# A change to a kernel

A Trainium2 kernel in raw Bass for eight cores. Each change is traced through the code before it is run; then its result is given, and at the end why.

## The inputs

From the reference program:

~~~python
D_MODEL = 1024
BATCH = 1
SEQ = 512
DEPTH = 1
HEAD_DIM = 64
ATTN_SCALE = HEAD_DIM ** -0.5
NSA_HEADS = 8
NSA_KV = 2
NSA_REP = NSA_HEADS // NSA_KV
NSA_WIDTH = NSA_HEADS * HEAD_DIM
CMP_LEN = 32
CMP_STRIDE = 16
CMP_HIDDEN = 256
SEL_LEN = 64
SEL_TOPN = 8
NSA_WINDOW = 512
SWA_HEADS = 8
SWA_KV = 2
SWA_REP = SWA_HEADS // SWA_KV
SWA_WIDTH = SWA_HEADS * HEAD_DIM
SWA_WINDOW = 128
Q_BLOCK = 128
D_FF = 2816
FFN_RES = 0.5
RMS_EPS = 1e-6
NEG_INF = -1e30
SEL_BONUS = 1e4
IN_SIZES = (NSA_WIDTH, 2 * NSA_KV * HEAD_DIM, 2 * NSA_KV * HEAD_DIM, 2 * NSA_KV * HEAD_DIM,
            3 * NSA_HEADS, SWA_WIDTH, 2 * SWA_KV * HEAD_DIM, 2 * D_MODEL)
IN_WIDTH = NSA_WIDTH + 6 * NSA_KV * HEAD_DIM + 3 * NSA_HEADS + SWA_WIDTH + 2 * SWA_KV * HEAD_DIM + 2 * D_MODEL
kernel_name = "hybrid_nsa_swa_sink_macaron_adaln"
_drawn_inputs = setup_inputs
def setup_inputs(seed: int = 0) -> dict:
    key = jax.random.key(seed)
    ks = jax.random.split(key, 25)
    L, D = DEPTH, D_MODEL
    def nrm(k, shape, scale):
        return jax.random.normal(k, shape, jnp.float32) * scale
    return {
        "x": nrm(ks[0], (BATCH, SEQ, D), 1.0),
        "c": nrm(ks[1], (BATCH, D), 1.0),
        "w_ada": nrm(ks[2], (L, D, 9 * D), D ** -0.5),
        "b_ada": nrm(ks[3], (L, 9 * D), 0.01),
        "g_ffn1": 1.0 + nrm(ks[4], (L, D), 0.02),
        "w1_gate": nrm(ks[5], (L, D, D_FF), D ** -0.5),
        "w1_up": nrm(ks[6], (L, D, D_FF), D ** -0.5),
        "w1_down": nrm(ks[7], (L, D_FF, D), D_FF ** -0.5),
        "g_mix": 1.0 + nrm(ks[8], (L, D), 0.02),
        "w_in": nrm(ks[9], (L, D, IN_WIDTH), D ** -0.5),
        "cmp_pos_k": nrm(ks[10], (L, CMP_LEN, HEAD_DIM), 0.1),
        "cmp_w1_k": nrm(ks[11], (L, CMP_LEN, HEAD_DIM, CMP_HIDDEN), (CMP_LEN * HEAD_DIM) ** -0.5),
        "cmp_w2_k": nrm(ks[12], (L, CMP_HIDDEN, HEAD_DIM), CMP_HIDDEN ** -0.5),
        "cmp_pos_v": nrm(ks[13], (L, CMP_LEN, HEAD_DIM), 0.1),
        "cmp_w1_v": nrm(ks[14], (L, CMP_LEN, HEAD_DIM, CMP_HIDDEN), (CMP_LEN * HEAD_DIM) ** -0.5),
        "cmp_w2_v": nrm(ks[15], (L, CMP_HIDDEN, HEAD_DIM), CMP_HIDDEN ** -0.5),
        "sinks": nrm(ks[16], (L, SWA_KV, SWA_REP), 1.0),
        "w_up_a": nrm(ks[17], (L, NSA_WIDTH, D), NSA_WIDTH ** -0.5),
        "w_up_b": nrm(ks[18], (L, SWA_WIDTH, D), SWA_WIDTH ** -0.5),
        "w_out": nrm(ks[19], (L, D, D), D ** -0.5),
        "g_ffn2": 1.0 + nrm(ks[20], (L, D), 0.02),
        "w2_gate": nrm(ks[21], (L, D, D_FF), D ** -0.5),
        "w2_up": nrm(ks[22], (L, D, D_FF), D ** -0.5),
        "w2_down": nrm(ks[23], (L, D_FF, D), D_FF ** -0.5),
        "g_final": 1.0 + nrm(ks[24], (D,), 0.02),
    }
def setup_inputs(seed=0):
    import zlib
    import numpy as np
    out = dict(_drawn_inputs(seed))
    spreads = {}
    factors = {'b_ada': 4.536,
     'g_ffn1': 6.8,
     'g_mix': 7.871,
     'cmp_pos_k': 8.0,
     'cmp_pos_v': 33.032,
     'g_ffn2': 7.691,
     'g_final': 8.091,
     'sinks': 8.0}
    for name, (base, spread) in spreads.items():
        noise = np.random.default_rng([zlib.crc32(name.encode()), seed]).standard_normal(out[name].shape)
        drawn = base * np.exp(spread * noise) if base else spread * noise
        out[name] = __import__('jax').numpy.asarray(drawn.astype(out[name].dtype))
    for name, factor in factors.items():
        out[name] = (out[name] * factor).astype(out[name].dtype)
    return out
~~~

## The kernel

This version passes the check below. Parts that the changes do not touch are left out, as marked.

~~~python
import math
from contextlib import ExitStack
import numpy as np
import concourse.bass as bass
from concourse import mybir
F32 = mybir.dt.float32
F32R = mybir.dt.float32r
I32 = mybir.dt.int32
ALU = mybir.AluOpType
ACT = mybir.ActivationFunctionType
AX = mybir.AxisListType
CORES = 8
P = 128
D = 1024
DT = D // P
T = 512
QT = T // P
# ... lines 18 to 20 left out
FT = FF // P
GROUPS = FT // 2
DH = 64
HEADS = 8
# ... lines 25 to 27 left out
CMP_LEN, CMP_STRIDE = 32, 16
NCB = T // CMP_STRIDE
# ... lines 30 to 36 left out
HALF = D // 2
X_TILES = 2
HT = T // 2
V_G, V_SLOPE, V_SINK, V_FLAG = 72, 104, 108, 112
V_END = 113
B_ALL, B_SWA, B_CMP = 0, T, T + 2 * P
# ... lines 43 to 51 stand in the diff
CHUNKS = -(-FF // CH)
chunk_width = lambda c: min(CH, FF - c * CH)
SLOT = 2048
# ... lines 55 to 64 left out
STREAM = Q + [n for both in zip(CW1["k"], CW1["v"]) for n in both] + GM[0] + GM[1] + UP[0] + UP[1] + OUT + GU[0]
# ... lines 66 to 77 left out
def counter():
    n = [0]
    def step(by=1):
# ... lines 81 to 83 left out
def split_terms(hi_a, lo_a, hi_b, lo_b):
    return ((hi_a, hi_b), (lo_a, hi_b), (hi_a, lo_b))
def allocate(nc, ctx):
# ... lines 87 to 89 left out
    def at(name, shape, dt, kb):
        return nc.alloc_sbuf_tensor_at(name, shape, dt, offset=base + int(kb * 1024))
# ... lines 92 to 96 left out
    k.at, k.sem = at, sem
    k.bank = [ctx.enter_context(nc.psum_tensor(f"bank{i}", [P, 512], F32)) for i in range(8)]
    k.hT = at("hT", [P, DT, T], F32, 0)
    k.uh = at("u_hi", [P, DT, T], F32R, 16)
    k.ul = at("u_lo", [P, DT, T], F32R, 32)
    k.vec = at("vec", [P, V_END], F32, 48)
    k.mod_raw = at("mod_raw", [P, 72], F32, 48.5)
    k.mod = at("mod", [P, 72], F32, 48.875)
    k.gain = at("gain", [P, 3, DT], F32, 49.25)
    k.gate = at("gate", [P, 3, DT], F32, 49.375)
    k.stat = at("stat", [P, 4, QT], F32, 49.5)
    k.rstd = at("rstd", [P, QT], F32, 49.5625)
    k.ones = at("ones", [P, 1], F32, 49.625)
    k.half = at("minus_half_mean", [P, 1], F32, 50.125)
    k.warm = at("table_warmer", [P, 1], F32, 49.6875)
# ... lines 112 to 117 left out
    k.idF = at("identF", [P, P], F32, 50.5)
    k.cw2 = at("cmp_w2", [P, 2, 2, DH], F32, 51)
    k.cpos = at("cmp_pos", [P, 2, CMP_LEN // 2], F32, 52)
    k.wgn = at("w_nsa_gates", [P, DT, 3 * HEADS], F32, 52.25)
    k.tab = at("distance_tables", [P, B_END], F32, 53.25)
    def parts(name, shape, raw_kb, hi_kb):
# ... lines 124 to 131 stand in the diff
    k.sil = at("f1_sil", [P, 2, T], F32, 122)
# ... lines 133 to 139 stand in the diff
    k.vraw = at("v_w_raw", [P, DT, 3 * P], F32, 170)
    k.vlo = at("v_w_lo", [P, DT, 3 * P], F32R, 170)
# ... lines 142 to 148 stand in the diff
            "kb": at("kT_sliding", [P, 2 * P], F32, 4)}
    k.v = at("values", [P, QT, 3, P], F32, 5)
    k.blk = at("cmp_blocks", [P, 2, CMP_LEN // 2, KV, NCB], F32, 142)
# ... lines 152 to 166 left out
    k.sq = at("own_squares", [P, DT, OWN], F32, 16)
    k.xn = at("own_xn", [P, DT, OWN], F32, 18)
# ... lines 169 to 176 left out
def norm_buffers(k, n, sq, total, xn, u32, ss, bc):
    s, at = Record(), k.at
    s.sq = at(f"sq{n}", [P, 4, T], F32, sq)
    s.sum = at(f"sq_sum{n}", [P, T], F32, total)
    s.xn = [at(f"xn{n}_{j}", [P, T], F32, kb) for j, kb in enumerate(xn)]
    s.u32 = [at(f"u32_{n}_{j}", [P, T], F32, kb) for j, kb in enumerate(u32)]
    s.s_sq, s.s_sum, s.s_sqmm, s.s_chain = (k.sem(f"n{n}_{x}") for x in ("sq", "sum", "sqmm", "chain"))
    s.s_rstd, s.s_bc, s.s_xn = (k.sem(f"n{n}_{x}") for x in ("rstd", "bc", "xn"))
    s.s_uh, s.s_u32, s.s_ul = (k.sem(f"n{n}_{x}") for x in ("uh", "u32", "ul"))
    s.ss, s.bc = [k.bank[i] for i in ss], [k.bank[i] for i in bc]
    return s
def tokens_of(half):
    return slice(0, T) if half is None else slice(half * HT, (half + 1) * HT)
def norm_scalar_square(k, s, act, t, half=None):
    if t >= 4:
        act.wait_ge(s.s_sum, (half or 0) * (DT - 2) + max(1, t - 4))
    cols = tokens_of(half)
    k.nc.scalar.activation(s.sq[:, t % 4, cols], k.hT[:, t, cols], ACT.Square).then_inc(s.s_sq, 1)
def norm_sum(k, s, eng, builder, t, half=None):
    eng.wait_ge(s.s_sq, (half or 0) * DT + t + 1)
    if t > 1 or half:
        eng.wait_ge(s.s_sum, (half or 0) * (DT - 2) + t - 1)
    cols = tokens_of(half)
    builder.tensor_tensor(s.sum[:, cols], s.sq[:, 0, cols] if t == 1 else s.sum[:, cols], s.sq[:, t % 4, cols],
                          ALU.add).then_inc(s.s_sum, 1)
def norm_tensor_sums(k, s, pe, half=None):
    cols, h = tokens_of(half), half or 0
    for first, squares in ((True, s.sum[:, cols]), (False, s.sq[:, (DT - 1) % 4, cols])):
# ... lines 205 to 212 left out
def norm_tensor_broadcast(k, s, pe, half=None):
    cols, h = tokens_of(half), half or 0
    pe.wait_ge(s.s_rstd, h + 1)
    for q in range((cols.stop - cols.start) // P):
        rstd = k.rstd[:, cols.start // P + q:cols.start // P + q + 1]
        mm = k.nc.tensor.matmul(s.bc[h][:, q * P:(q + 1) * P], rstd.to_broadcast([P, P]), k.idF[:, :],
                                start=True, stop=True)
    mm.then_inc(s.s_bc, 1)
def vector_rsqrt(k, dve, chain, total, rstd, done, before=0):
    parts, cols = rstd.shape
    v, i, half, y = (k.stat[0:parts, j, 0:cols] for j in range(4))
    V = k.nc.vector
# ... lines 225 to 235 left out
    for step in range(3):
# ... lines 237 to 245 left out
def norm_xn(k, s, eng, builder, rms, t, half=None):
    if t >= 3:
        eng.wait_ge(s.s_u32, (half or 0) * DT + t - 2)
    cols = tokens_of(half)
    builder.tensor_tensor(s.xn[t % 3][:, cols], k.hT[:, t, cols], rms, ALU.mult).then_inc(s.s_xn, 1)
def norm_low(k, s, eng, builder, t, half=None):
    eng.wait_ge(s.s_u32, (half or 0) * DT + t + 1)
    cols = tokens_of(half)
    builder.tensor_tensor(k.ul[:, t, cols], s.u32[t % 3][:, cols], k.uh[:, t, cols].bitcast(F32), ALU.subtract)\
        .then_inc(s.s_ul, 1)
def norm_scalar_modulate(k, s, act, A, B, t, half=None):
    cols, h = tokens_of(half), half or 0
    act.wait_ge(s.s_xn, h * DT + t + 1)
    k.nc.scalar.activation(k.uh[:, t, cols], s.xn[t % 3][:, cols], ACT.Identity, bias=B[:, t:t + 1],
                           scale=A[:, t:t + 1]).then_inc(s.s_uh, 1)
    if t >= 3:
        act.wait_ge(s.s_ul, h * DT + t - 2)
    k.nc.scalar.activation(s.u32[t % 3][:, cols], s.xn[t % 3][:, cols], ACT.Identity, bias=B[:, t:t + 1],
                           scale=A[:, t:t + 1]).then_inc(s.s_u32, 1)
def split_hi(k, act, hi, raw, done):
    k.nc.scalar.activation(hi, raw, ACT.Copy).then_inc(done, 1)
def split_lo(builder, lo, raw, hi, done):
    builder.tensor_tensor(lo, raw, hi.bitcast(F32), ALU.subtract).then_inc(done, 1)
def build(nc, a):
    with ExitStack() as ctx:
# ... lines 271 to 282 stand in the diff
        s_gate, s_up, s_sil = pair("gate"), pair("up"), pair("silu")
        s_hid, s_hid_hi, s_hid_lo = pair("hid"), pair("hid_hi"), pair("hid_lo")
        s_raw_dn = pair("dn_in")
        s_dn_hi, s_dn_lo, s_dn_mm, s_bank = S("f1_dn_hi"), S("f1_dn_lo"), S("f1_down"), S("f1_down_bank_free")
        s_kv_in, s_k_hi, s_k_lo, s_v_hi, s_v_lo = S("kv_w_in"), S("k_w_hi"), S("k_w_lo"), S("v_w_hi"), S("v_w_lo")
        s_slot = [S(f"slot_in{j}") for j in range(SLOTS)]
        s_used = S("slot_used")
        s_k, s_k_out, s_v, s_v_out = S("k_projected"), S("k_copied"), S("v_projected"), S("v_copied")
# ... lines 291 to 325 left out
            pe.wait_ge(s_slot[PLACE[i]], 16 * loads)
        GLAST = GROUPS - 1
# ... lines 328 to 348 stand in the diff
                order.append((b, p))
                turned[b, p] = len(order)
# ... lines 351 to 359 left out
        def scores_bank(b, p):
# ... lines 361 to 364 left out
            return bank[g if b == "kb" else 2 + g][:, pr * w:(pr + 1) * w]
        with nc.Block() as block:
# ... lines 367 to 421 stand in the diff
                    if g == 2:
# ... lines 423 to 429 stand in the diff
                    elif g == 4:
# ... lines 431 to 438 stand in the diff
                        sp.wait_ge(s_used, FREED_BY[i])
                    elif j == 0:
                        sp.wait_ge(s_up[1], GROUPS)
                    elif j == 2:
                        sp.wait_ge(s_dn_mm, DT * GLAST)
# ... lines 444 to 452 left out
                    elif j == 12:
                        sp.wait_ge(s_k, KTS)
                        sp.wait_ge(s_v, QT)
                    sp.dma_start(k.slot[j][:, :], a.stream[i]).then_inc(s_slot[j], 16)
                sp.wait_ge(s_h3, 3)
                sp.dma_start(a.out.rearrange("(t p) n -> p t n", p=P), k.out[:, :, :]).then_inc(s_store, 16)
                sp.wait_ge(s_store, 16)
# ... lines 460 to 475 stand in the diff
                    norm_sum(k, n2, pool, G, t, 1)
                pool.wait_ge(s_bank, DT * GROUPS + DT)
                G.tensor_copy(k.ho[:, :, :], k.hT[:, :, OWN0:T]).then_inc(s_ho, 1)
                for t in range(DT):
                    pool.wait_ge(n2.s_u32, DT + t + 1)
                    G.tensor_copy(k.uo[:, t], n2.u32[t % 3][:, OWN0:T]).then_inc(s_uo, 1)
                wide = lambda x: x.unsqueeze(2).to_broadcast([P, DT, OWN])
                pool.wait_ge(s_h2, 2)
                G.tensor_tensor(k.hg[:, :, :], k.ho[:, :, :], wide(k.gain[:, 2]), ALU.mult).then_inc(n3.s_u, 1)
                pool.wait_ge(s_h3, 2)
                G.tensor_tensor(k.hg[:, :, :], k.ho[:, :, :], wide(k.vec[:, V_G + 3 * DT:V_G + 4 * DT]), ALU.mult)\
                    .then_inc(n4.s_u, 1)
            @block.scalar
# ... lines 489 to 506 stand in the diff
                        act.wait_ge(s_raw_dn[s], (g + 1) * 16)
                        split_hi(k, act, hi[:, s], raw[:, s], s_dn_hi)
                def silu(g, s):
                    act.wait_ge(s_gate[s], g + 1)
                    if g >= 1:
                        act.wait_ge(s_hid[s], g)
                    A.activation(k.sil[:, s], gu_bank(g, s, 0)[:, :], ACT.Silu).then_inc(s_sil[s], 1)
# ... lines 514 to 545 stand in the diff
                act.wait_ge(s_ada_used, len(ADA_ORDER))
                split_hi(k, act, k.vhi[:, :, :], k.vraw[:, :, :], s_v_hi)
                def square2(half, t):
                    act.wait_ge(s_bank, DT * (GLAST + half) + t + 1)
# ... lines 550 to 621 left out
                exps("kb")
# ... lines 623 to 643 left out
                def own_squares(o, h_done):
                    for h in range(2):
                        act.wait_ge(h_done, h + 1)
                        tiles = slice(h * QT, (h + 1) * QT)
# ... lines 648 to 650 left out
                for c in range(CHUNKS):
# ... lines 652 to 658 left out
                    A.activation(k.hidT2[:, c % 2, 0:n].rearrange("p f i -> p (f i)"), bank[4 + c % 2][:, 0:n * OWN],
                                 ACT.Copy).then_inc(s_hT2_out, 1)
                rows_out(STREAM[-1], s_d2_out)
                own_squares(n4, s_h3)
            @block.vector
# ... lines 664 to 689 stand in the diff
                def hidden(g, s):
                    dve.wait_ge(s_sil[s], g + 1)
                    dve.wait_ge(s_up[s], g + 1)
                    V.tensor_tensor(k.hid[:, s], k.sil[:, s], gu_bank(g, s, 1)[:, :], ALU.mult)\
                        .then_inc(s_hid[s], 1)
                def hidden_lo(g, s):
                    dve.wait_ge(s_hid_hi[s], g + 1)
                    x = g % 2 * 2 + s
                    V.tensor_tensor(k.hidl[:, x], k.hid[:, s], k.hidh[:, x].bitcast(F32), ALU.subtract)\
                        .then_inc(s_hid_lo[s], 1)
                def add_down(g, m):
                    dve.wait_ge(s_dn_mm, g * DT + m + 1)
# ... lines 702 to 758 stand in the diff
                            dve.wait_ge(s_k_hi, i + 1)
                            split_lo(V, k.klo[:, i], k.kraw[:, i], k.khi[:, i], s_k_lo)
                        dve.wait_ge(s_ada_used, len(ADA_ORDER))
                        V.tensor_tensor(k.mod[:, 3 * DT:], k.mod_raw[:, 3 * DT:], k.vec[:, 3 * DT:9 * DT], ALU.add)\
                            .then_inc(s_mod, 1)
                        dve.wait_ge(s_mod, 3)
# ... lines 765 to 915 left out
                for h in range(2):
                    tiles = slice(h * QT, (h + 1) * QT)
# ... lines 918 to 933 left out
            def _(pe):
                M = nc.tensor.matmul
                def gate_up(g, s, kts, parts=(0, 1)):
                    _, hi, lo = gu_parts(g, s)
                    for part in parts:
                        out = gu_bank(g, s, part)[:, :]
                        for kt in kts:
                            for j, (w, x) in enumerate(split_terms(hi[:, part, kt], lo[:, part, kt],
                                                                   k.uh[:, kt], k.ul[:, kt])):
                                mm = M(out, w, x, start=(kt == 0 and j == 0), stop=(kt == DT - 1 and j == 2))
# ... lines 944 to 958 stand in the diff
                            for j, (l, r) in enumerate(split_terms(hi[:, s, w], lo[:, s, w], k.hidh[:, x], k.hidl[:, x])):
                                mm = M(bank[4 + m % 4][:, :], l, r, start=(s == 0 and j == 0), stop=(s == 1 and j == 2))
                        mm.then_inc(s_dn_mm, 1)
                def down_last(half, m):
                    _, hi, lo = k.dn_last
# ... lines 964 to 970 left out
                    elif u >= len(LAST_BANKS):
                        pe.wait_ge(s_bank, GLAST * DT + u - len(LAST_BANKS) + 1)
                    for s in range(2):
                        x = GLAST % 2 * 2 + s
                        for j, (l, r) in enumerate(split_terms(hi[:, s, w], lo[:, s, w], k.hidh[:, x, cols],
                                                               k.hidl[:, x, cols])):
# ... lines 977 to 1004 stand in the diff
                for m in range(DT):
                    if m == 2:
# ... lines 1007 to 1043 left out
                def both_halves(out, x, w, n, first, last):
                    for h in range(2):
                        mm = M(out[h * OWN:(h + 1) * OWN, 0:n], x, w[:, h * n:(h + 1) * n], start=first, stop=last,
                               skip_group_check=True)
# ... lines 1048 to 1247 left out
    return np.concatenate([every, slide, cmp_], axis=1).astype(np.float32), (t >= CMP_LEN - 1).astype(np.float32)
def kernel(**inputs):
# ... lines 1250 to 1254 left out
    at = {"qn": 0, "kc": 512, "vc": 640, "ks": 768, "vs": 896, "kw": 1024, "vw": 1152, "gn": 1280, "qs": 1304,
          "kb": 1816, "vb": 1944, "ga": 2072, "gb": 2072 + D}
    tiles = lambda w: w.reshape(-1, P, w.shape[-1])
    part = lambda name, n: w_in[:, at[name]:at[name] + n]
# ... lines 1259 to 1267 left out
    put(Q, tiles(np.concatenate([part("qn", HEADS * DH)[:, head_order], part("qs", HEADS * DH)[:, head_order]],
                                axis=1)))
# ... lines 1270 to 1277 left out
    gate_order = (np.arange(2)[:, None, None] * 3 + np.arange(3)[None, :, None]
                  + np.arange(PAIRS)[None, None, :] * 6).reshape(-1)
    by_output = lambda w: w.reshape(DT, P, FT, P).transpose(2, 1, 0, 3)
# ... lines 1281 to 1287 stand in the diff
        wgn=tiles(part("gn", 3 * HEADS)[:, gate_order]).transpose(1, 0, 2),
        cw2=np.stack([x[n][0].reshape(2, P, DH).transpose(1, 0, 2) for n in ("cmp_w2_k", "cmp_w2_v")], axis=1),
        cpos=np.stack([x[n][0].reshape(CMP_LEN // 2, P).T for n in ("cmp_pos_k", "cmp_pos_v")], axis=1),
        stream=np.stack([blocks[n] for n in STREAM]), ident=np.eye(P, dtype=np.float32))
    shared = {n: np.ascontiguousarray(v) for n, v in shared.items()}
    vec = [cols(x["b_ada"][0])] + [cols(x[n].reshape(D)) for n in ("g_ffn1", "g_mix", "g_ffn2", "g_final")]
    vec += [halves(np.asarray(SLOPES, np.float32)), halves(x["sinks"].reshape(HEADS))]
    cores = []
# ... lines 1296 to 1309 stand in the diff
    r = run(nc, [{f"in_{n}": v for n, v in core.items()} for core in cores], core_ids=list(range(CORES)))
    return np.concatenate([np.ascontiguousarray(r.results[core]["out_T"].T) for core in range(CORES)], axis=0)[None]
~~~

## The check

Each version is built for the chip and then run in the instruction-level simulator with its race detector on. The run must end, and the outputs must be finite and agree with the reference within bounds. A version can fail by a data race, a semaphore race, a deadlock, NaN or inf, wrong values, a read of memory that it has not written, or a refusal by the build. The simulator fills memory that was never written with NaN and refuses most reads of bytes that still belong to an earlier tile.

## Change 1, to the kernel above

~~~diff
--- before.py
+++ after.py
@@ -43,9 +43,14 @@
 B_END = B_CMP + NCB
 ADA_ORDER = [c * DT + t for t in range(DT) for c in (0, 1)] + list(range(2 * DT, 9 * DT))
 ADA_RING = 4
-ADA_FIRST = 16
-ADA_EXTRA = 8
+ADA_EXTRA = 4
+ADA_BUFS = ADA_RING + ADA_EXTRA
+ADA_GATE = 3 * DT
 ADA_PER_GROUP = 6
+FIRST = 4
+FIRST_W = FIRST * 2 * P
+SLICES = 5
+WARM = 12
 K_TILES = ["kc", "vc", "ks", "kw", "kb"]
 KTS = len(K_TILES)
 CH = 512
@@ -124,8 +129,9 @@
         return (at(f"f1_raw_{name}", shape, F32, raw_kb), at(f"f1_hi_{name}", shape, F32R, hi_kb),
                 at(f"f1_lo_{name}", shape, F32R, raw_kb))
     k.gu = parts("gu", [P, 2, 2, DT, P], 58, 74)
-    k.gu_early = [parts(f"gu_early{s}", [P, 2, DT, P], kb, kb + 8) for s, kb in enumerate((150, 182))]
+    k.first = parts("first", [P, SLICES, FIRST, 2, P], 150, 170)
     k.dn = parts("dn", [P, 2, D], 90, 98)
+    k.dn_early = parts("dn_early", [P, 2, D], 150, 158)
     k.dn_last = parts("dn_last", [P, 2, D], 58, 66)
     k.hidh = at("f1_hid_hi", [P, 4, T], F32R, 106)
     k.hidl = at("f1_hid_lo", [P, 4, T], F32R, 114)
@@ -133,7 +139,9 @@
     k.hid = at("f1_hid", [P, 2, T], F32, 126)
     k.ada = at("ada_ring", [P, ADA_RING, D], F32, 130)
     k.cbc = at("c_broadcast", [P, D], F32, 146)
-    k.ada_extra = [at(f"ada_extra{j}", [P, D], F32, kb) for j, kb in enumerate((166, 170, 174, 178, 118, 122, 126, 198))]
+    k.ada_extra = [at(f"ada_extra{j}", [P, D], F32, kb) for j, kb in enumerate((190, 194, 198, 202))]
+    k.c_row = at("c_row", [1, D], F32, 112)
+    k.ones_row = at("ones_row", [1, P], F32, 116)
     k.kraw = at("k_w_raw", [P, KTS, DT, P], F32, 150)
     k.klo = at("k_w_lo", [P, KTS, DT, P], F32R, 150)
     k.khi = at("k_w_hi", [P, KTS, DT, P], F32R, 182)
@@ -142,7 +150,8 @@
     k.vhi = at("v_w_hi", [P, DT, 3 * P], F32R, 130)
     k.uo = at("u_own", [P, DT, OWN], F32, 202)
     k.ho = at("h_own", [P, DT, OWN], F32, 204)
-    k.norm1 = norm_buffers(k, 1, sq=90, total=98, xn=(106, 108, 110), u32=(112, 114, 116), ss=(4,), bc=(5,))
+    k.sq1 = at("sq1", [P, 4, T], F32, 90)
+    k.y1 = [at(f"y1_{j}", [P, T], F32, kb) for j, kb in enumerate((106, 108, 110))]
     k.rms1 = at("rms1_broadcast", [P, T], F32, 100)
     k.norm2 = norm_buffers(k, 2, sq=142, total=122, xn=(124, 126, 128), u32=(110, 112, 118), ss=(2, 6), bc=(3, 7))
     k.kT = {"ks": at("kT_selected", [P, T], F32, 0), "kw": at("kT_window", [P, T], F32, 2),
@@ -271,12 +280,18 @@
         k = allocate(nc, ctx)
         S = k.sem
         bank = k.bank
-        n1, n2 = k.norm1, k.norm2
+        n2 = k.norm2
         s_vec, s_c, s_consts, s_idf, s_ones = S("vec_in"), S("c_in"), S("consts_in"), S("identity_in"), S("ones_set")
         s_x = [S(f"x_in{part}") for part in range(DT // X_TILES)]
         s_csil = S("c_silu")
-        s_ada_raw = [S(f"ada_in{j}") for j in range(ADA_RING + ADA_EXTRA)]
+        s_ada_raw = [S(f"ada_in{j}") for j in range(ADA_BUFS)]
         s_ada_used, s_rms1 = S("ada_used"), S("rms1_copied")
+        s_c_spread = S("c_spread")
+        s_sq1, s_ss1, s_chain1, s_rstd1, s_bc1 = (S(f"n1_{x}") for x in ("sq", "sums", "chain", "rstd", "bc"))
+        s_y1, s_uh1, s_ul1 = (S(f"n1_{x}") for x in ("y", "uh", "ul"))
+        s_slice_in = [S(f"first_in{j}") for j in range(SLICES)]
+        s_slice_hi, s_slice_lo, s_step = S("first_hi"), S("first_lo"), S("first_step")
+        bank_ss1, bank_bc1 = bank[7], bank[6]
         s_mod1, s_mod = S("mod1_ready"), S("mod_ready")
         pair = lambda name: [S(f"f1_{name}{s}") for s in range(2)]
         s_raw_gu, s_gu_hi, s_gu_lo = pair("gu_in"), pair("gu_hi"), pair("gu_lo")
@@ -328,21 +343,19 @@
         row_halves = [slice(h * HALF // 2, (h + 1) * HALF // 2) for h in range(2)]
         LAST_BANKS = (4, 5, 6, 7, 0, 1)
         V_BANK = (2, 3, 7, 5)
-        early = ADA_FIRST + 4
-        ada_of_group = [[early], list(range(early + 1, 3 * DT))]
-        ada_of_group += [list(range(i, i + ADA_PER_GROUP)) for i in range(3 * DT, len(ADA_ORDER), ADA_PER_GROUP)]
+        ada_of_group = [[], [], list(range(ADA_GATE, ADA_GATE + ADA_PER_GROUP))]
+        ada_of_group += [list(range(i, i + ADA_PER_GROUP))
+                         for i in range(ADA_GATE + ADA_PER_GROUP, len(ADA_ORDER), ADA_PER_GROUP)]
         ada_of_group += [[] for _ in range(GROUPS - len(ada_of_group))]
-        def ada_buffer(i):
-            first = ADA_RING + ADA_EXTRA
-            j = i if i < first else (i - first) % ADA_RING
-            return j, 1 + (i - first) // ADA_RING if i >= first else 0
         def ada_weights(i):
-            j, _ = ada_buffer(i)
+            j = i % ADA_BUFS
             return k.ada[:, j] if j < ADA_RING else k.ada_extra[j - ADA_RING][:, :]
         def gu_parts(g, s):
-            return [x[:, :] for x in k.gu_early[s]] if g == 1 else [x[:, s] for x in k.gu]
+            return [x[:, s] for x in k.gu]
+        def dn_parts(g):
+            return k.dn_last if g == GLAST else k.dn_early if g == 1 else k.dn
         def gu_bank(g, s, part):
-            return bank[6 + part if (g, s) == (1, 0) else part * 2 + s]
+            return bank[(4 if g == 1 else 0) + part * 2 + s]
         turned, order = {}, []
         for b in BR:
             for p in range(PAIRS):
@@ -367,55 +380,53 @@
             @block.sync
             def _(sp):
                 def load_ada(i):
-                    j, before = ada_buffer(i)
-                    if before:
-                        last = max(x for x in range(i) if ada_buffer(x)[0] == j)
-                        sp.wait_ge(s_ada_used, last + 1)
-                    sp.dma_start(ada_weights(i), a.w_ada[ADA_ORDER[i]]).then_inc(s_ada_raw[j], 16)
+                    if i >= ADA_BUFS:
+                        sp.wait_ge(s_ada_used, i - ADA_BUFS + 1)
+                    sp.dma_start(ada_weights(i), a.w_ada[ADA_ORDER[i]]).then_inc(s_ada_raw[i % ADA_BUFS], 16)
+                def load_slice(kt):
+                    if kt >= SLICES:
+                        sp.wait_ge(s_step, kt - SLICES + 1)
+                    sp.dma_start(k.first[0][:, kt % SLICES].rearrange("p f c n -> p (f c n)"), a.gu_first[kt])\
+                        .then_inc(s_slice_in[kt % SLICES], 16)
                 def load_gu(g, s):
-                    if g == 1:
-                        sp.wait_ge(s_gu_lo[s], 1)
-                    elif g == 2:
-                        sp.wait_ge(s_up[s], 1)
-                        sp.wait_ge(s_gu_lo[s], 2)
-                    elif g >= 1:
+                    if g >= 3:
                         sp.wait_ge(s_up[s], g)
-                    sp.dma_start(gu_parts(g, s)[0], a.gu1[g * 2 + s]).then_inc(s_raw_gu[s], 16)
+                    sp.dma_start(gu_parts(g, s)[0], a.gu1[g * 2 + s - FIRST]).then_inc(s_raw_gu[s], 16)
                 def load_dn(g):
-                    last = g == GLAST
-                    if last:
+                    if g == GLAST:
                         sp.wait_ge(s_up[0], GROUPS)
                         sp.wait_ge(s_dn_hi, 2 * g)
-                    elif g >= 1:
+                    elif g == 0:
+                        sp.wait_ge(s_ss1, DT)
+                    elif g == 1:
+                        sp.wait_ge(s_up[1], 2)
+                    elif g == 2:
+                        sp.wait_ge(s_dn_mm, DT)
+                    else:
                         sp.wait_ge(s_dn_mm, DT * g)
                     for s in range(2):
-                        sp.dma_start((k.dn_last if last else k.dn)[0][:, s], a.dn1[g * 2 + s])\
-                            .then_inc(s_raw_dn[s], 16)
-                sp.dma_start(k.vec[:, :], a.vec).then_inc(s_vec, 16)
-                xT = a.xT.rearrange("(t p) n -> p t n", p=P)
+                        sp.dma_start(dn_parts(g)[0][:, s], a.dn1[g * 2 + s]).then_inc(s_raw_dn[s], 16)
+                sp.dma_start(k.c_row[:, :], a.c).then_inc(s_c, 16)
                 for part in range(DT // X_TILES):
                     tiles = slice(part * X_TILES, (part + 1) * X_TILES)
-                    sp.dma_start(k.hT[:, tiles], xT[:, tiles]).then_inc(s_x[part], 16)
-                sp.dma_start(k.cbc[:, :], a.c.to_broadcast([P, D])).then_inc(s_c, 16)
-                load_gu(0, 0)
-                load_ada(0)
-                load_ada(1)
-                load_gu(0, 1)
-                for i in range(2, ADA_FIRST):
-                    if i == 6:
-                        load_gu(1, 0)
+                    sp.dma_start(k.hT[:, tiles], a.xT[:, tiles]).then_inc(s_x[part], 16)
+                sp.dma_start(k.vec[:, :], a.vec).then_inc(s_vec, 16)
+                for kt in range(DT):
+                    load_ada(2 * kt)
+                    load_ada(2 * kt + 1)
+                    load_slice(kt)
+                load_gu(2, 0)
+                load_gu(2, 1)
+                load_dn(0)
+                for i in range(2 * DT, ADA_GATE):
                     load_ada(i)
-                load_gu(1, 1)
-                for i in range(ADA_FIRST, 3 * DT):
-                    if i == ADA_FIRST + 4:
-                        load_dn(0)
-                    load_ada(i)
-                load_gu(2, 0)
-                for g in range(GROUPS):
-                    pieces = [i + ADA_RING for i in ada_of_group[g] if 3 * DT <= i + ADA_RING < len(ADA_ORDER)]
+                load_dn(1)
+                for g in range(2, GROUPS):
+                    first = ADA_GATE if g == 2 else ADA_GATE + ADA_BUFS + (g - 3) * ADA_PER_GROUP
+                    pieces = [i for i in range(first, ADA_GATE + ADA_BUFS + (g - 2) * ADA_PER_GROUP) if i < len(ADA_ORDER)]
                     for i in pieces[:3]:
                         load_ada(i)
-                    if 2 <= g < GLAST:
+                    if g < GLAST:
                         load_gu(g + 1, 0)
                     for i in pieces[3:]:
                         load_ada(i)
@@ -423,7 +434,7 @@
                         for dst, src in ((k.cw2[:, :, :, :], a.cw2), (k.cpos[:, :, :], a.cpos),
                                          (k.wgn[:, :, :], a.wgn), (k.tab[:, :], a.tab)):
                             sp.dma_start(dst, src).then_inc(s_consts, 16)
-                    if 1 <= g < GLAST:
+                    if g < GLAST:
                         load_gu(g + 1, 1)
                     if g == 3:
                         sp.dma_start(k.kraw[:, 0:2], a.wk[:, 0:2]).then_inc(s_kv_in, 16)
@@ -431,8 +442,7 @@
                         sp.dma_start(k.kraw[:, 2:], a.wk[:, 2:]).then_inc(s_kv_in, 16)
                     elif g == 5:
                         sp.dma_start(k.vraw[:, :, :], a.wv).then_inc(s_kv_in, 16)
-                    if g >= 1:
-                        load_dn(g)
+                    load_dn(g)
                 for i, name in enumerate(STREAM):
                     j = PLACE[i]
                     if FREED_BY[i]:
@@ -460,16 +470,8 @@
             @block.gpsimd
             def _(pool):
                 G = nc.gpsimd
+                G.memset(k.ones_row[:, :], 1.0).then_inc(s_ones, 1)
                 G.memset(k.ones[:, :], 1.0).then_inc(s_ones, 1)
-                pool.wait_ge(s_gu_hi[0], 1)
-                raw, hi, lo = gu_parts(0, 0)
-                split_lo(G, lo, raw, hi, s_gu_lo[0])
-                pool.wait_ge(s_rms1, 1)
-                norm_xn(k, n1, pool, G, k.rms1[:, :], 0)
-                for t in range(DT):
-                    if t + 1 < DT:
-                        norm_xn(k, n1, pool, G, k.rms1[:, :], t + 1)
-                    norm_low(k, n1, pool, G, t)
                 pool.wait_ge(s_v_hi, 1)
                 split_lo(G, k.vlo[:, :, :], k.vraw[:, :, :], k.vhi[:, :, :], s_v_lo)
                 for t in range(1, DT - 1):
@@ -489,18 +491,24 @@
             def _(act):
                 A = nc.scalar
                 act.dma_start(k.idF[:, :], a.ident).then_inc(s_idf, 16)
+                for h in range(2):
+                    act.wait_ge(s_c_spread, h + 1)
+                    A.activation(k.cbc[:, h * HALF:(h + 1) * HALF], bank[h][:, :], ACT.Silu).then_inc(s_csil, 1)
                 for t in range(DT):
                     if t % X_TILES == 0:
                         act.wait_ge(s_x[t // X_TILES], 16)
-                    norm_scalar_square(k, n1, act, t)
-                act.wait_ge(s_c, 16)
-                A.activation(k.cbc[:, :], k.cbc[:, :], ACT.Silu).then_inc(s_csil, 1)
+                    if t >= 4:
+                        act.wait_ge(s_ss1, t - 3)
+                    A.activation(k.sq1[:, t % 4], k.hT[:, t], ACT.Square).then_inc(s_sq1, 1)
+                def slice_hi(kt):
+                    act.wait_ge(s_slice_in[kt % SLICES], (kt // SLICES + 1) * 16)
+                    split_hi(k, act, k.first[1][:, kt % SLICES], k.first[0][:, kt % SLICES], s_slice_hi)
                 def gu_hi(g, s):
-                    act.wait_ge(s_raw_gu[s], (g + 1) * 16)
+                    act.wait_ge(s_raw_gu[s], (g - 1) * 16)
                     raw, hi, _ = gu_parts(g, s)
                     split_hi(k, act, hi, raw, s_gu_hi[s])
                 def dn_hi(g):
-                    raw, hi, _ = k.dn_last if g == GLAST else k.dn
+                    raw, hi, _ = dn_parts(g)
                     if g == GLAST:
                         act.wait_ge(s_up[1], GROUPS)
                     for s in range(2):
@@ -514,32 +522,46 @@
                 def hid_hi(g, s):
                     act.wait_ge(s_hid[s], g + 1)
                     A.activation(k.hidh[:, g % 2 * 2 + s], k.hid[:, s], ACT.Copy).then_inc(s_hid_hi[s], 1)
-                gu_hi(0, 0)
-                act.wait_ge(n1.s_bc, 1)
-                A.activation(k.rms1[:, :], n1.bc[0][:, :], ACT.Copy).then_inc(s_rms1, 1)
-                gu_hi(0, 1)
+                slice_hi(0)
                 for t in range(DT):
-                    act.wait_ge(s_mod1, 2 * t + 2)
-                    norm_scalar_modulate(k, n1, act, k.gain[:, 0], k.mod[:, 0:DT], t)
-                    if t == 2:
-                        gu_hi(1, 0)
-                gu_hi(1, 1)
-                A.activation(k.warm[:, :], k.ones[:, :], ACT.Silu)
-                for g in range(GROUPS):
+                    act.wait_ge(s_y1, t + 1)
+                    A.activation(k.uh[:, t], k.y1[t % 3][:, :], ACT.Identity, bias=k.mod[:, t:t + 1]).then_inc(s_uh1, 1)
+                    if t == 0:
+                        A.activation(k.rms1[:, :], bank_bc1[:, :], ACT.Copy).then_inc(s_rms1, 1)
+                    if t + 1 < DT:
+                        slice_hi(t + 1)
+                gu_hi(2, 0)
+                silu(0, 0)
+                silu(0, 1)
+                hid_hi(0, 0)
+                silu(1, 0)
+                hid_hi(0, 1)
+                silu(1, 1)
+                hid_hi(1, 0)
+                hid_hi(1, 1)
+                gu_hi(2, 1)
+                dn_hi(0)
+                silu(2, 0)
+                dn_hi(1)
+                gu_hi(3, 0)
+                silu(2, 1)
+                act.wait_ge(s_dn_mm, DT)
+                hid_hi(2, 0)
+                hid_hi(2, 1)
+                gu_hi(3, 1)
+                for g in range(3, GROUPS):
                     silu(g, 0)
-                    if g >= 2:
-                        dn_hi(g - 1)
+                    dn_hi(g - 1)
                     hid_hi(g, 0)
                     silu(g, 1)
-                    if 1 <= g < GLAST:
+                    if g < GLAST:
                         gu_hi(g + 1, 0)
                     hid_hi(g, 1)
-                    if 1 <= g < GLAST:
+                    if g < GLAST:
                         gu_hi(g + 1, 1)
-                    if g == 0:
-                        dn_hi(0)
                     if g == GLAST - 1:
                         act.wait_ge(s_kv_in, 48)
+                        act.wait_ge(s_ada_used, len(ADA_ORDER))
                         for i in range(KTS):
                             split_hi(k, act, k.khi[:, i], k.kraw[:, i], s_k_hi)
                 dn_hi(GLAST)
@@ -664,26 +686,39 @@
             def _(dve):
                 V = nc.vector
                 def ada(i):
-                    (j, before), tile = ada_buffer(i), ADA_ORDER[i]
-                    if i == 0:
-                        dve.wait_ge(s_csil, 1)
-                    dve.wait_ge(s_ada_raw[j], 16 * (before + 1))
+                    tile = ADA_ORDER[i]
+                    dve.wait_ge(s_ada_raw[i % ADA_BUFS], 16 * (i // ADA_BUFS + 1))
                     V.scalar_tensor_tensor(ada_weights(i), ada_weights(i), 1.0, k.cbc[:, :], ALU.mult, ALU.mult,
                                            accum_out=k.mod_raw[:, tile:tile + 1]).then_inc(s_ada_used, 1)
                 def mod1(t):
                     dve.wait_ge(s_ada_used, 2 * t + 2)
-                    both = lambda x: x.rearrange("p (c n) -> p c n", c=2)[:, :, t:t + 1]
-                    V.tensor_tensor(both(k.mod[:, 0:2 * DT]), both(k.mod_raw[:, 0:2 * DT]), both(k.vec[:, 0:2 * DT]),
-                                    ALU.add).then_inc(s_mod1, 1)
-                    dve.wait_ge(s_mod1, 2 * t + 1)
-                    V.scalar_tensor_tensor(k.gain[:, 0, t:t + 1], k.mod[:, DT + t:DT + t + 1], 1.0,
-                                           k.vec[:, V_G + t:V_G + t + 1], ALU.add, ALU.mult).then_inc(s_mod1, 1)
+                    V.tensor_tensor(k.mod[:, t:t + 1], k.mod_raw[:, t:t + 1], k.vec[:, t:t + 1], ALU.add)\
+                        .then_inc(s_mod1, 1)
+                    V.scalar_tensor_tensor(k.gain[:, 0, t:t + 1], k.mod_raw[:, DT + t:DT + t + 1],
+                                           k.vec[:, V_G + t:V_G + t + 1], k.gain[:, 0, t:t + 1], ALU.mult, ALU.add)\
+                        .then_inc(s_mod1, 1)
+                def first_y(t):
+                    dve.wait_ge(s_mod1, 2 * t + 3)
+                    if t == 0:
+                        dve.wait_ge(s_bc1, 1)
+                    elif t == 1:
+                        dve.wait_ge(s_rms1, 1)
+                    V.scalar_tensor_tensor(k.y1[t % 3][:, :], k.hT[:, t], k.gain[:, 0, t:t + 1],
+                                           k.rms1[:, :] if t else bank_bc1[:, :], ALU.mult, ALU.mult).then_inc(s_y1, 1)
+                def first_low(t):
+                    dve.wait_ge(s_uh1, t + 1)
+                    V.scalar_tensor_tensor(k.ul[:, t], k.y1[t % 3][:, :], k.mod[:, t:t + 1], k.uh[:, t].bitcast(F32),
+                                           ALU.add, ALU.subtract).then_inc(s_ul1, 1)
+                def slice_lo(kt):
+                    dve.wait_ge(s_slice_hi, kt + 1)
+                    raw, hi, lo = (x[:, kt % SLICES] for x in k.first)
+                    split_lo(V, lo, raw, hi, s_slice_lo)
                 def gu_lo(g, s):
-                    dve.wait_ge(s_gu_hi[s], g + 1)
+                    dve.wait_ge(s_gu_hi[s], g - 1)
                     raw, hi, lo = gu_parts(g, s)
                     split_lo(V, lo, raw, hi, s_gu_lo[s])
                 def dn_lo(g):
-                    raw, hi, lo = k.dn_last if g == GLAST else k.dn
+                    raw, hi, lo = dn_parts(g)
                     for s in range(2):
                         dve.wait_ge(s_dn_hi, g * 2 + 1 + s)
                         split_lo(V, lo[:, s], raw[:, s], hi[:, s], s_dn_lo)
@@ -702,57 +737,72 @@
                     V.scalar_tensor_tensor(k.hT[:, m], bank[4 + m % 4][:, :], k.gate[:, 0, m:m + 1], k.hT[:, m],
                                            ALU.mult, ALU.add).then_inc(s_bank, 1)
                 dve.wait_ge(s_vec, 16)
-                for t in range(1, DT - 1):
-                    norm_sum(k, n1, dve, V, t)
-                dve.wait_ge(n1.s_sqmm, 1)
-                vector_rsqrt(k, dve, n1.s_chain, n1.ss[0][:, 0:QT], k.rstd[:, :], n1.s_rstd)
+                V.scalar_tensor_tensor(k.gain[:, 0], k.vec[:, DT:2 * DT], 1.0, k.vec[:, V_G:V_G + DT], ALU.add, ALU.mult)\
+                    .then_inc(s_mod1, 1)
+                dve.wait_ge(s_ss1, DT)
+                vector_rsqrt(k, dve, s_chain1, bank_ss1[:, 0:QT], k.rstd[:, :], s_rstd1)
+                dve.wait_ge(s_csil, 2)
+                ada(0)
+                ada(1)
+                dve.wait_ge(s_mod1, 1)
+                mod1(0)
                 for t in range(DT):
-                    ada(2 * t)
-                    ada(2 * t + 1)
-                    mod1(t)
-                    if t == 0:
-                        gu_lo(0, 1)
-                    if t == 3:
-                        gu_lo(1, 0)
-                for i in range(ADA_FIRST, early - 2):
+                    first_y(t)
+                    slice_lo(t)
+                    first_low(t)
+                    if t + 1 < DT:
+                        ada(2 * t + 2)
+                        ada(2 * t + 3)
+                        mod1(t + 1)
+                gu_lo(2, 0)
+                for g in range(2):
+                    for s in range(2):
+                        hidden(g, s)
+                        hidden_lo(g, s)
+                gu_lo(2, 1)
+                dn_lo(0)
+                for i in range(2 * DT, ADA_GATE):
                     ada(i)
-                gu_lo(1, 1)
-                for i in range(early - 2, early):
+                dve.wait_ge(s_ada_used, ADA_GATE)
+                V.tensor_tensor(k.mod[:, 2 * DT:3 * DT], k.mod_raw[:, 2 * DT:3 * DT],
+                                k.vec[:, 2 * DT:3 * DT], ALU.add).then_inc(s_mod, 1)
+                dve.wait_ge(s_mod, 1)
+                V.tensor_scalar(k.gate[:, 0], k.mod[:, 2 * DT:3 * DT], 0.5, None, ALU.mult).then_inc(s_mod, 1)
+                dve.wait_ge(s_mod, 2)
+                pieces = ada_of_group[2]
+                for i in pieces[:3]:
                     ada(i)
-                for g in range(GROUPS):
+                hidden(2, 0)
+                dn_lo(1)
+                for i in pieces[3:]:
+                    ada(i)
+                hidden(2, 1)
+                for m in range(DT):
+                    add_down(0, m)
+                hidden_lo(2, 0)
+                hidden_lo(2, 1)
+                gu_lo(3, 0)
+                for m in range(DT):
+                    add_down(1, m)
+                gu_lo(3, 1)
+                for g in range(3, GROUPS):
                     pieces = ada_of_group[g]
-                    if g >= 2:
-                        for i in pieces[:3]:
-                            ada(i)
+                    for i in pieces[:3]:
+                        ada(i)
                     hidden(g, 0)
                     hidden_lo(g, 0)
-                    if g >= 2:
-                        dn_lo(g - 1)
-                        for i in pieces[3:]:
-                            ada(i)
-                    if g == 1:
-                        for i in pieces:
-                            ada(i)
-                        dve.wait_ge(s_ada_used, 3 * DT)
-                        V.tensor_tensor(k.mod[:, 2 * DT:3 * DT], k.mod_raw[:, 2 * DT:3 * DT],
-                                        k.vec[:, 2 * DT:3 * DT], ALU.add).then_inc(s_mod, 1)
-                        dve.wait_ge(s_mod, 1)
-                        V.tensor_scalar(k.gate[:, 0], k.mod[:, 2 * DT:3 * DT], 0.5, None, ALU.mult).then_inc(s_mod, 1)
-                        dve.wait_ge(s_mod, 2)
-                    if 1 <= g < GLAST:
+                    dn_lo(g - 1)
+                    for i in pieces[3:]:
+                        ada(i)
+                    if g < GLAST:
                         gu_lo(g + 1, 0)
                     hidden(g, 1)
                     hidden_lo(g, 1)
-                    if g == 0:
-                        dn_lo(0)
-                        for i in pieces:
-                            ada(i)
                     if g == GLAST:
                         dn_lo(g)
-                    if g >= 1:
-                        for m in range(DT):
-                            add_down(g - 1, m)
-                    if 1 <= g < GLAST:
+                    for m in range(DT):
+                        add_down(g - 1, m)
+                    if g < GLAST:
                         gu_lo(g + 1, 1)
                     if g == GLAST - 1:
                         for i in range(KTS):
@@ -944,15 +994,16 @@
                         if kts[-1] == DT - 1:
                             mm.then_inc((s_gate, s_up)[part][s], 1)
                 def down(g):
-                    _, hi, lo = k.dn_last if g == GLAST else k.dn
+                    _, hi, lo = dn_parts(g)
                     pe.wait_ge(s_dn_lo, g * 2 + 2)
                     for s in range(2):
                         pe.wait_ge(s_hid_lo[s], g + 1)
                     for m in range(DT):
                         if g or m >= 4:
                             pe.wait_ge(s_bank, g * DT + m - 3)
-                        elif m == 2:
+                        elif m == 0:
                             pe.wait_ge(s_hid[0], 2)
+                            pe.wait_ge(s_hid[1], 2)
                         w = slice(m * P, (m + 1) * P)
                         for s in range(2):
                             x = g % 2 * 2 + s
@@ -977,28 +1028,51 @@
                             mm = M(bank[LAST_BANKS[u % len(LAST_BANKS)]][:, 0:HT], l, r, start=(s == 0 and j == 0),
                                    stop=(s == 1 and j == 2))
                     mm.then_inc(s_dn_mm, 1)
-                pe.wait_ge(s_ones, 1)
+                pe.wait_ge(s_ones, 2)
+                pe.wait_ge(s_c, 16)
+                for h in range(2):
+                    M(bank[h][:, :], k.ones_row[:, :], k.c_row[:, h * HALF:(h + 1) * HALF], start=True, stop=True)\
+                        .then_inc(s_c_spread, 1)
                 pe.wait_ge(s_idf, 16)
-                norm_tensor_sums(k, n1, pe)
-                norm_tensor_broadcast(k, n1, pe)
-                lag = 2
-                for step in range(DT + lag):
-                    if step < DT:
-                        pe.wait_ge(n1.s_ul, step + 1)
-                        for s in range(2):
-                            if step == 0:
-                                pe.wait_ge(s_gu_lo[s], 1)
-                            gate_up(0, s, (step,))
-                    if step >= lag:
-                        pe.wait_ge(s_gu_lo[0], 2)
-                        gate_up(1, 0, (step - lag,))
-                for g in range(1, GROUPS):
-                    for s in range(2) if g > 1 else (1,):
-                        pe.wait_ge(s_gu_lo[s], g + 1)
+                for _ in range(WARM):
+                    M(bank[3][:, 0:P], k.idF[:, :], k.idF[:, :], start=True, stop=True)
+                for t in range(DT):
+                    pe.wait_ge(s_sq1, t + 1)
+                    for q in range(QT):
+                        mm = M(bank_ss1[:, q:q + 1], k.sq1[:, t % 4, q * P:(q + 1) * P], k.ones[:, :],
+                               start=(t == 0 and q == 0), stop=(t == DT - 1), skip_group_check=True)
+                    mm.then_inc(s_ss1, 1)
+                pe.wait_ge(s_rstd1, 1)
+                for q in range(QT):
+                    mm = M(bank_bc1[:, q * P:(q + 1) * P], k.rstd[:, q:q + 1].to_broadcast([P, P]), k.idF[:, :],
+                           start=True, stop=True)
+                mm.then_inc(s_bc1, 1)
+                pe.wait_ge(s_csil, 2)
+                for kt in range(DT):
+                    pe.wait_ge(s_slice_lo, kt + 1)
+                    pe.wait_ge(s_ul1, kt + 1)
+                    if kt == 0:
+                        pe.wait_ge(s_rms1, 1)
+                    _, hi, lo = (x[:, kt % SLICES] for x in k.first)
+                    for f in range(FIRST):
+                        for part in range(2):
+                            out = gu_bank(f // 2, f % 2, part)[:, :]
+                            for j, (w, x) in enumerate(split_terms(hi[:, f, part], lo[:, f, part], k.uh[:, kt],
+                                                                   k.ul[:, kt])):
+                                mm = M(out, w, x, start=(kt == 0 and j == 0), stop=(kt == DT - 1 and j == 2))
+                            if kt == DT - 1:
+                                mm.then_inc((s_gate, s_up)[part][f % 2], 1)
+                    if kt < DT - 1:
+                        mm.then_inc(s_step, 1)
+                for g in range(2, GROUPS):
+                    for s in range(2):
+                        pe.wait_ge(s_gu_lo[s], g - 1)
                         pe.wait_ge(s_sil[s], g)
                         gate_up(g, s, range(DT), (0,))
                         pe.wait_ge(s_hid[s], g)
                         gate_up(g, s, range(DT), (1,))
+                    if g == 2:
+                        down(0)
                     down(g - 1)
                 for m in range(DT):
                     down_last(0, m)
@@ -1281,7 +1355,9 @@
     halves = lambda v: np.repeat(v.reshape(PAIRS, 2).T, OWN, axis=0)
     shared = dict(
         c=x["c"], w_ada=x["w_ada"][0].T.reshape(9 * DT, P, D),
-        gu1=np.stack([by_output(x["w1_gate"][0]), by_output(x["w1_up"][0])], axis=2),
+        gu_first=np.stack([tiles(x[n][0][:, :FIRST * P]).reshape(DT, P, FIRST, P) for n in ("w1_gate", "w1_up")],
+                          axis=3).reshape(DT, P, FIRST_W),
+        gu1=np.stack([by_output(x["w1_gate"][0]), by_output(x["w1_up"][0])], axis=2)[FIRST:],
         dn1=x["w1_down"][0].reshape(FT, P, D),
         wk=np.stack([tiles(part(n, P)).transpose(1, 0, 2) for n in K_TILES], axis=1),
         wv=tiles(np.concatenate([part(n, P) for n in ("vs", "vw", "vb")], axis=1)).transpose(1, 0, 2),
@@ -1296,14 +1372,14 @@
     for core in range(CORES):
         table, flag = _tables(core)
         rolled = np.roll(x["x"][0], -OWN * (core + 1), axis=0)
-        cores.append(dict(shared, xT=np.ascontiguousarray(rolled.T), tab=table,
+        cores.append(dict(shared, xT=np.ascontiguousarray(rolled.T.reshape(DT, P, T).transpose(1, 0, 2)), tab=table,
                           vec=np.ascontiguousarray(np.concatenate(vec + [flag], axis=1))))
     nc = bacc.Bacc("TRN2", target_bir_lowering=False, num_devices=CORES)
     dram = {n: nc.dram_tensor(f"in_{n}", v.shape, mybir.dt.from_np(v.dtype), kind="ExternalInput").ap()
             for n, v in cores[0].items()}
     a = Record()
-    (a.c, a.w_ada, a.gu1, a.dn1, a.wk, a.wv, a.wgn, a.cw2, a.cpos, a.stream, a.ident, a.xT, a.tab,
-     a.vec) = (dram[n] for n in ("c", "w_ada", "gu1", "dn1", "wk", "wv", "wgn", "cw2", "cpos", "stream",
+    (a.c, a.w_ada, a.gu_first, a.gu1, a.dn1, a.wk, a.wv, a.wgn, a.cw2, a.cpos, a.stream, a.ident, a.xT, a.tab,
+     a.vec) = (dram[n] for n in ("c", "w_ada", "gu_first", "gu1", "dn1", "wk", "wv", "wgn", "cw2", "cpos", "stream",
                                  "ident", "xT", "tab", "vec"))
     a.out = nc.dram_tensor("out_T", (D, OWN), F32, kind="ExternalOutput").ap()
     build(nc, a)
~~~

### Trace

1. Inventory of the diff.
 - Constants: 8 ada buffers (`ADA_BUFS`), `SLICES = 5`, `FIRST = 4`.
 - Memory: `first` raw 150-170 and hi 170-190; `dn_early` 150-158 and 158-166; `ada_extra` 190-206; `c_row` 112; `ones_row` 116; `sq1` 90-98; `y1` 106-112. `gu_early` and `norm1` go.
 - Semaphores: new `s_c_spread`, `s_*1`, `s_slice_*`, `s_step`. Banks: 7 for sums, 6 for the broadcast, group 1 in 4-7.
 - SP: new load order and waits. Pool: norm work removed. ACT, DVE, PE: new prologue, groups 0 and 1 together, group 2 written out.
 - Host: `gu_first`, `gu1[FIRST:]`, `xT` as (P, DT, T).

2. Sizes. A slice is 4·2·128·4 = 4 KiB, five make 20 KiB, so raw ends at 170 and hi at 190. The ada extras end at 206. Host `gu_first` is (8,128,4,2,128) flattened to 1024 columns, matching `"p f c n -> p (f c n)"`. `gu1[g*2+s-FIRST]` gives row 0 for (2,0). Shapes agree.

3. c broadcast. PE waits `s_ones` 2 and `s_c` 16, then multiplies `ones_row` [1,128] by `c_row` [1,512] into banks 0 and 1. ACT reads each at `s_c_spread` h+1. Does a slice matmul reach bank 0 early? `pe.wait_ge(s_csil, 2)` closes that.

4. Sums in bank 7. Only t=0, q=0 has start. The Trainium skill's page on PSUM says that this clears the bits of the whole bank, so columns 1..3 overwrite at t=0 and add afterwards. Square slots: t=4 waits `s_ss1` 1, t=7 waits 4, each freeing slot t-4.

5. Modulation. `gain = (1+b)*g` sets `s_mod1` to 1, and `mod1(0)` follows a wait for 1. Then `gain += raw*g` gives (1+b+raw)*g. `first_y(t)` waits 2t+3: 3 at t=0, 17 at t=7, equal to 1+2(t+1). `hT` has landed, since `s_ss1` 8 follows all squares. The unwritten `k.mod[:, DT:2*DT]` has no printed reader.

6. Bank 6. DVE reads it in `first_y(0)`. ACT copies it after `s_y1` 1, so the two readers do not meet. PE writes it at f=2, part 1, after `s_ul1` 1 and `s_rms1` 1. Bank 7 is written at f=3, long after the rsqrt. DVE takes one PSUM input.

7. `y1` ring. Slot 0 is rewritten at t=3. ACT's read at t=0 was waited for by `first_low(0)`; DVE's own read lies behind later DVE instructions whose `s_ada_used` increments were waited for. `first_low(t)` waits `s_uh1` t+1, which follows `s_y1` t+1.

8. Slice ring. `load_slice(5)` waits `s_step` 1 and slice 7 waits 3, both after PE's last read of that slot. ACT's hi write waits 32 on the same slot's semaphore. The per-slot semaphores never have two loads outstanding.

9. Ada ring. Load 12 waits used 5, load 23 waits 16, load 36 waits 29. Group 2 loads 24..31 and group 3 loads 32..37; DVE uses 24..29 and 30..35. No gap.

10. Reused bytes. `dn_early` is loaded at `s_up[1]` 2, PE's last slice matmul. `kraw[:, 0:2]` is loaded after `load_gu(4,1)`, which waits `s_up[1]` 4; PE issues `down(1)` before `gate_up(3,1)` and matmuls complete in order. `khi` 182-202 meets the extras; ACT now waits for `s_ada_used` 72. `uo` at 202 is written after the last `add_down`. `dn` hi covers `rms1`, but `dn_hi(0)` comes after `s_y1` 8. `hidh[0..2]` covers `y1`: `silu(0,0)` waits for a gate that follows `s_ul1` 8.

11. Does group 2 deadlock? SP `load_gu(3,0)` needs `s_up[0]` 3, which needs `gu_lo(2,0)` and `s_hid[0]` 2; DVE reaches both first. `down(0)` at m=4 needs `s_bank` 1, from `add_down(0,0)`, after `hidden(2,1)`. That needs `silu(2,1)`, which follows `gu_hi(3,0)`, whose load was just allowed. ACT then waits `s_dn_mm` 8 before `hid_hi(2,*)`, and DVE's `add_down(0,*)` precede `hidden_lo(2,*)`. `down(1)` at m=0 needs `s_bank` 5. No cycle. Banks 4-7 are free at m=0 through `s_hid` 2 on both.

12. Counts on the down-weight semaphore. Both loads do `.then_inc(s_raw_dn[s], 16)`, and `dn_hi(g)` waits `(g + 1) * 16`. Must load 0 have landed before load 1 is issued? Load 0 goes out after `s_ss1` 8. Load 1's own wait is only `sp.wait_ge(s_up[1], 2)`. That value comes from PE after the slice loop, whose waits are `s_slice_lo`, `s_ul1`, `s_rms1` and `s_csil`; none depends on `dn` load 0. The first wait on load 0 is ACT's `s_raw_dn[0] >= 16` in `dn_hi(0)`, placed after `hid_hi(1,1)` and `gu_hi(2,1)`, and SP does not wait for it.

13. So both DMAs may be in flight on `s_raw_dn[0]`, and likewise on `s_raw_dn[1]`, while ACT waits for 16. The Trainium skill's page on DMA says completion is not FIFO per issuing engine, and that early increments of a later DMA can satisfy a wait meant for the earlier one. The separate buffer `dn_early` took away the old ordering, where load 1 waited `s_dn_mm` 8. The earlier code had `sp.wait_ge(s_gu_lo[s], 1)` before `load_gu(1, s)`, although its buffer was separate too; that wait kept one load per semaphore.

14. Other repeats. `load_dn(2)` waits `s_dn_mm` 8; that needs `s_bank` 4, hence `add_down(0,3)`, after `dn_lo(1)`, so load 1 has landed. `load_gu(3,s)` waits `s_up[s]` 3, after `gu_lo(2,s)`. `s_kv_in` is awaited at 48 before `kraw`, the full count. Only down loads 0 and 1 are open.

15. Weighing. Values, space, banks and progress all hold. The remaining fault is the wait for 16 on `s_raw_dn`, which increments of either load can meet. It exists in the ordering graph on every run, though by timing load 0 would normally land much earlier, so values would likely be right. With the race detector on, the forecast is a report of a semaphore race at `dn_hi(0)`. The doubt is whether the detector treats same-queue DMA increments as ordered.

Verdict before the run: it fails with a semaphore race (chance of passing: 27 in 100).

### Result

The version failed with a semaphore race.

~~~text
SemaphoreRace: Activation (I-634) waits for semaphore $167 f1_dn_in0 >= 16, which can be met by SP (I-213) (incremented it to 16) and also by SP (I-232) (incremented it to 32): on hardware the wait may pass after either.
~~~

## Trying a fix

Steps 12 and 13 found this: ACT's `dn_hi(0)` waits for `f1_dn_in0` >= 16, SP's I-213 is down load 0 and I-232 load 1. Load 1 needs `s_dn_hi` 2, which shows both waits passed; `dn_hi(0)` needs nothing SP issues later.

~~~diff
--- before.py
+++ after.py
@@ -401,4 +401,5 @@
                     elif g == 1:
                         sp.wait_ge(s_up[1], 2)
+                        sp.wait_ge(s_dn_hi, 2)
                     elif g == 2:
                         sp.wait_ge(s_dn_mm, DT)
~~~

ACT raises `s_dn_hi` to 2 only after waiting for 16 on both down semaphores, so load 1's increments follow both waits. Ada loads 16 to 23 and `load_gu(2, 1)` stand before the new wait, and `dn_hi(0)` needs nothing later, so no cycle appears. Load 2 is already ordered through `dn_lo(1)` and `add_down(0, 3)`. The remaining risk is a second fault in the large change that the first report hid, perhaps through lines left out. Chance of passing: 86 in 100.

The patched version passed the check.

The pass confirms that the new wait removes the race and brings no deadlock, in the simulator and not on a chip. It adds more order than needed: `s_raw_dn[0]` and `s_raw_dn[1]` at 16, waited for by SP, would do. With `s_dn_hi` 2, load 1 and all that SP issues after it also wait for ACT's splits of both halves of load 0. The separate buffer `dn_early` stays.

## Why change 1 failed

The deciding rule is in the Trainium skill's page on DMA: with two DMAs in flight on one semaphore, early engine completions of the later one can fill the earlier count. Before the change, load 1 waited for `s_dn_mm` 8, which implied that load 0 had been consumed.

On a chip, ACT could therefore split bytes of the `dn` raw buffer that load 0 has not yet written, though load 0 has a long lead; not run.

The trace in hindsight. Steps 12 and 13 decided it, and they hold: they name both loads, the wait for 16 and the missing link between `s_up[1]` 2 and load 0.

The result settles the doubt in step 15: the detector does not take two DMAs as ordered on one semaphore merely because SP issued both. The report covers the s = 0 semaphore; the same fault for s = 1, claimed in step 13, is likely, since the same lines serve both, and the patched version's one wait covers both. Its pass supports, in the simulator, the absence of a cycle in step 11, with one more SP wait in the chain, and the buffer reuse in steps 7 to 10.

To carry over. When a load gets its own buffer and so loses the wait that kept it behind the previous load's use, check whether both still count on one semaphore. If no wait proves that the first load has landed before the second is issued, the increments of either can meet a wait for less than the full count of both.
